# A change to a kernel

A Trainium2 kernel in raw Bass. Each change is traced through the code before it is run; then its result is given, and at the end why.

## The inputs

From the reference program:

~~~python
D_MODEL = 1024
BATCH = 1
SEQ = 256
DEPTH = 1
CONV_C = 1024
CONV_W = 31
FOX_HEADS = 16
FOX_HD = 64
FOX_W = FOX_HEADS * FOX_HD
Q_BLOCK = 128
IN_SPLITS = (CONV_C, CONV_C, FOX_W, FOX_W, FOX_W, FOX_HEADS, D_MODEL, D_MODEL)
IN_COLS = sum(IN_SPLITS)
PEER_HEADS = 8
PEER_NKEYS = 128
PEER_EXPERTS = PEER_NKEYS * PEER_NKEYS
PEER_DK = 256
PEER_TOPK = 16
PEER_CHUNK = 128
EPS = 1e-6
NEG = -1e30
MEM_LEN = 256
MIX_WIDTH = 768
N_BRANCHES = 3
RNN_BLOCKS = 8
RNN_BLOCK = MIX_WIDTH // RNN_BLOCKS
RNN_CONV = 4
LRU_C = 8.0
GLA_HEADS = 4
GLA_DK = MIX_WIDTH // 2 // GLA_HEADS
GLA_DV = MIX_WIDTH // GLA_HEADS
GLA_LOW_RANK = 16
GLA_NORMALIZER = 16.0
GLA_CHUNK = 64
MEM_HEADS = 4
MEM_HEAD_DIM = MIX_WIDTH // MEM_HEADS
D_FF = 3 * D_MODEL
FFN_CONV = 3
IN_SPLITS_2 = (MIX_WIDTH, GLA_HEADS * GLA_DK, GLA_HEADS * GLA_DK, GLA_HEADS * GLA_DV,
             GLA_HEADS * GLA_DV, GLA_LOW_RANK, MEM_HEADS * MEM_HEAD_DIM, N_BRANCHES * D_MODEL)
N_IN = sum(IN_SPLITS_2)
def setup_inputs(seed=0):
    out = dict(first_inputs(seed))
    for name, value in second_inputs(seed + 1).items():
        if name != "x":
            out[name + "_2"] = value
    return out
def setup_inputs(seed=0):
    import zlib
    import numpy as np
    out = dict(_drawn_inputs(seed))
    spreads = {}
    factors = {'norm_mix_2': 3.541,
     'rnn_conv_b_2': 23.264,
     'rg_b_a_2': 200.0,
     'rg_b_x_2': 64.0,
     'gla_b_decay_2': 21.751,
     'gla_norm_2': 8.0,
     'mem_norm_2': 8.0,
     'norm_ffn_2': 12.233,
     'ffn_conv_b_2': 24.776,
     'final_norm_2': 23.399}
    for name, (base, spread) in spreads.items():
        noise = np.random.default_rng([zlib.crc32(name.encode()), seed]).standard_normal(out[name].shape)
        drawn = base * np.exp(spread * noise) if base else spread * noise
        out[name] = __import__('jax').numpy.asarray(drawn.astype(out[name].dtype))
    for name, factor in factors.items():
        out[name] = (out[name] * factor).astype(out[name].dtype)
    return out
~~~

## The kernel

This version passes the check below. Parts that the changes do not touch are left out, as marked.

~~~python
from contextlib import ExitStack
import math
import numpy as np
import concourse.bass as bass
from concourse import mybir
F32 = mybir.dt.float32
F32R = mybir.dt.float32r
BF16 = mybir.dt.bfloat16
U32 = mybir.dt.uint32
ALU = mybir.AluOpType
ACT = mybir.ActivationFunctionType
AX = mybir.AxisListType
P = 128
T = 256
TT = T // P
D = 1024
KD = D // P
# ... lines 18 to 25 left out
HEADS, HD = 16, 64
QB = T // P
PH, NK, DK, TOPK = 8, 128, 256, 16
# ... lines 29 to 39 left out
GH, GDK, GDV, LOW = 4, 96, 192, 16
GCHUNK = 64
# ... lines 42 to 69 left out
        self.index = index
        self.raw = raw
        self.bank = bank
        self.split = split
        self.landing = {}
        self.last = {}
# ... lines 76 to 78 left out
    plan, order = {}, []
# ... lines 80 to 83 left out
        plan[name] = []
# ... lines 85 to 122 left out
def build(nc, t):
    plan, order = plan_chunks()
    ctx = ExitStack()
    with ctx:
        def sb(name, shape, dt=F32):
            return ctx.enter_context(nc.sbuf_tensor(name, shape, dt))
        def sem(name):
            return ctx.enter_context(nc.semaphore(name))
        gemm = [ctx.enter_context(nc.psum_tensor(f"gemm{i}", [P, 512], F32)) for i in range(BANKS)]
        aux = [ctx.enter_context(nc.psum_tensor(f"aux{i}", [P, 512], F32)) for i in range(4)]
        def pair(bank, rows=P):
            return bank[0:rows, :].rearrange("p (n t) -> p n t", n=2)
# ... lines 135 to 183 left out
        sq = carve(KD, T)
        zc = carve(KD, PADC + T)
        zv = carve(KD, T)
# ... lines 187 to 189 left out
        vtok = carve(TT, D)
# ... lines 191 to 197 left out
        ob = carve(KD, T)
        x_sq = zv
        ga = carve(KD, T)
# ... lines 201 to 284 left out
        (params_in, consts, squared, sumsq, stdev, rstd_done, normed, h_ready, h_rounded, h_split,
# ... lines 286 to 289 left out
         ob_ready, mix_ready) = [sem(n) for n in (
# ... lines 291 to 321 left out
        def par(name, col=0, rows=P, n=1):
            c = PCOL[name] + col
            return params[0:rows, c:c + n]
# ... lines 325 to 328 left out
        def moved(eng, chunks):
            for b in sorted({c.bank for c in chunks}):
                eng.wait_ge(evacuated[b], max(c.bank_use for c in chunks if c.bank == b))
# ... lines 332 to 352 left out
        def _(sp):
# ... lines 354 to 357 left out
            def load(c, v, src):
                last = c.last[v]
                if last is not None and last.split is not None:
                    sp.wait_ge(lo_ready[v], last.split + 1)
                elif last is not None:
                    sp.wait_ge(tile_done[v], last.index + 1)
# ... lines 364 to 451 left out
        def _(pe):
            def product(c, m, it=None, x=(h_hi, h_lo), rows=P, ready=None):
                for v in range(2):
                    product_tile(c, v, m, it, x, rows, ready)
            def product_tile(c, v, m, it=None, x=(h_hi, h_lo), rows=P, ready=None):
# ... lines 457 to 463 left out
                out = pair(gemm[c.bank], m)[:, v, :]
# ... lines 465 to 477 left out
            def narrow(c, m, src):
# ... lines 479 to 481 left out
                for k in range(KD):
                    mm = pe.matmul(gemm[c.bank][0:m, 0:T], w[:, k, :], src[:, k, :],
# ... lines 484 to 487 left out
            def by_token(c, x=(h_hi, h_lo)):
                pe.wait_ge(evacuated[c.bank], c.bank_use - 1)
                def part(x, w, v, begins=False, ends=False):
                    for tt in range(TT):
                        for k in range(KD // 2):
                            mm = pe.matmul(pair(gemm[c.bank])[:, tt, :],
# ... lines 494 to 504 left out
            def sum_pair(i, n, src=sq, bank=aux[3]):
# ... lines 506 to 511 left out
            def sum_squares(i, src=sq):
# ... lines 513 to 516 left out
            for j in range(4):
                for c in plan[f"conv_in{j}"]:
                    product(c, P, ready=(h_rounded, h_split, 0, 2) if c.index == 0 else None)
            narrow(plan["f"][0], HEADS, sq)
            for c in plan["q"] + plan["k"]:
                product(c, P)
            for c in plan["v"]:
                by_token(c)
            product(plan["ga"][0], P)
            pe.wait_ge(conv_done, 1)
            for k in range(KD):
                mm = pe.matmul(aux[2][:, 0:T], ones[:, :], zv[:, k, :], start=(k == 0), stop=(k == KD - 1))
            mm.then_inc(mean_ready, 1)
            product(plan["ga"][1], P)
            pe.wait_ge(ln_squared, 2)
# ... lines 532 to 539 stand in the diff
                if u >= 2:
                    pe.wait_ge(scores_moved, u - 1)
                pe.matmul(aux[u % 2][:, 0:nk], qT[lo:lo + HD, h // 2, qb * P:(qb + 1) * P],
                          kT[lo:lo + HD, h // 2, 0:nk], start=True, stop=False)
                pe.matmul(aux[u % 2][:, 0:nk], sel[:, h, :], fc8[:, 0:nk],
                          start=False, stop=True).then_inc(scores_ready, 1)
            def turn_probs(u):
                qb = u % QB
                pe.wait_ge(probs_ready, u + 1)
                if u >= 1:
                    pe.wait_ge(pT_ready, u)
                for kb in range(qb + 1):
                    mm = pe.transpose(aux[2][:, kb * P:(kb + 1) * P], p_sb[:, u % 2, kb * P:(kb + 1) * P],
                                      ident[:, :])
                mm.then_inc(pT_psum, 1)
            def values(u):
# ... lines 556 to 574 stand in the diff
                if u >= 3:
                    values(u - 3)
                for v, at in enumerate((u + 2, u)):
                    if at in GATE_STEPS:
                        product_tile(plan["gb"][GATE_STEPS.index(at)], v, P)
                    if at in CONV_STEPS:
                        if u + 2 == CONV_STEPS[0]:
                            pe.wait_ge(y_split, 2)
                        product_tile(plan["conv_out"][CONV_STEPS.index(at)], v, P, x=(y_hi, y_lo))
            pe.wait_ge(ob_split, KD)
            for c in plan["fox_out"]:
                product(c, P, x=(x_hi, x_lo))
            for i, c in enumerate(plan["mix_out"]):
                product(c, P, x=(y_hi, y_lo), ready=(y_rounded, y_split, 2, 2) if i == 0 else None)
# ... lines 589 to 591 left out
            for c in plan["peer_q"]:
                product(c, P, ready=(h_rounded, h_split, 4, 2) if c is plan["peer_q"][0] else None)
# ... lines 594 to 596 left out
            moved(pe, plan["peer_q"])
# ... lines 598 to 609 left out
            def expert_scores(first, last):
                with pe.Fori(first, last) as it:
                    for c in plan["u"][:BANKS]:
                        product(c, P, it)
# ... lines 614 to 630 left out
            with pe.Fori(0, ITS // 2) as it:
                for s in range(BANKS):
                    gate_planes(0, s, it)
                    product(plan["u"][HALF + s], P, it)
            moved(pe, plan["u"])
            for b in range(4):
                pe.matmul(gemm[b][:, :], zeros[:, :],
                          zeros[:, :].unsqueeze(1).to_broadcast([P, 4, P]), start=True, stop=False,
                          skip_group_check=True)
            def expert_values(c, it):
                for v in range(2):
                    pe.wait_ge(hi_ready[v], it * BANKS + (c.split + 1))
                    steps = ((w_hi, a_hi, a_rounded), (w_hi, a_lo, a_split), (w_lo, a_hi, lo_ready[v]))
                    for w, a, ready in steps:
                        n = c.split + 1 if w is w_lo else c.index - plan["ev"][0].index + 1
                        pe.wait_ge(ready, it * BANKS + n)
                        for d in range(KD):
                            mm = pe.matmul(pair(gemm[d // 2])[:, d % 2, :], w[v][:, d * P:(d + 1) * P],
# ... lines 649 to 656 left out
            for first, last in ((HALF, MEM_NORM), (MEM_NORM, 2 * HALF)):
                with pe.Fori(0, (last - first) // BANKS) as it:
                    for c in plan["ev"][first:first + BANKS]:
                        expert_values(c, it)
                if first == HALF:
                    sum_squares(2, mem_sq)
            for b in range(4):
                pe.matmul(gemm[b][:, :], zeros[:, :],
# ... lines 665 to 667 left out
            for i, c in enumerate(plan["mem_k"]):
                pe.wait_ge(x2_done, c.bank + 1)
                product(c, C96, x=(h_lo, mem_lo))
# ... lines 671 to 676 left out
            for c in plan["z_rnn"]:
                product(c, C96, ready=(h_rounded, h_split, 8, 2) if c is plan["z_rnn"][0] else None)
            narrow(plan["dec"][0], LOW, sq)
            for c in plan["zq"] + plan["zk"]:
                product(c, C96)
            moved(pe, plan["dec"])
            pe.wait_ge(wdec_in, 16)
            for h in range(GH):
                mm = pe.matmul(pair(aux[h // 2], GDK)[:, h % 2, :], wdec[:, h, :], dec, start=True, stop=True)
# ... lines 686 to 698 left out
            def mem_scores(u):
                h, qb = divmod(u, QB)
# ... lines 701 to 744 left out
            for h in range(GH):
                for n in range(NCH):
                    lo, cols = (n % 2) * GCHUNK, slice(n * GCHUNK, (n + 1) * GCHUNK)
# ... lines 748 to 755 left out
            for n in range(NCH - 1):
                lo = (n % 2) * GCHUNK
# ... lines 758 to 773 left out
            def gla_out(h):
                for parity in range(2):
                    lo = parity * GCHUNK
# ... lines 777 to 790 left out
            def gla_sumsq(h):
                pe.wait_ge(o_squared, 2 * h + 2)
                for vh in range(2):
                    mm = pe.matmul(aux[2 * (h % 2)][0:C96, 0:T], ones[0:C96, 0:C96], sq[0:C96, 2 * h + vh, :],
                                   start=(vh == 0), stop=(vh == 1))
                mm.then_inc(o_sumsq, 1)
            for h0 in range(0, GH, 2):
                for i, stage in enumerate((gla_out, gla_sumsq)):
# ... lines 799 to 801 left out
                    product(plan["branch0"][h0 + i], P, x=a_parts, rows=C96)
            for c in plan["gate1"]:
                product(c, P)
            pe.wait_ge(outb_split, 2)
            for c in plan["branch1"]:
                product(c, P, x=b_parts, rows=C96)
            for c in plan["gate2"]:
                product(c, P)
            pe.wait_ge(outc_split, 2)
            for c in plan["branch2"]:
                product(c, P, x=c_parts, rows=C96)
            for i, c in enumerate(plan["out2"]):
                product(c, P, x=m_parts, ready=(m_rounded, m_split, 0, 2) if i == 0 else None)
# ... lines 815 to 817 left out
            for c in plan["up"][:BANKS]:
                product(c, P, ready=(h_rounded, h_split, 12, 2) if c is plan["up"][0] else None)
            with pe.Fori(1, KF // BANKS) as it:
                for c in plan["up"][:BANKS]:
                    product(c, P, it)
            moved(pe, plan["up"])
            for i, c in enumerate(plan["down"]):
                pr, g = divmod(i, 3)
                pe.wait_ge(ffn_split, KD * (g + 1) if pr == 0 else KF)
                for v in range(2):
                    for w, x, ready in ((w_hi, f_hi, hi_ready), (w_hi, f_lo, hi_ready), (w_lo, f_hi, lo_ready)):
                        pe.wait_ge(ready[v], c.split + 1)
                        for k in range(KD):
                            mm = pe.matmul(pair(aux[pr])[:, v, :], w[v][:, k * P:(k + 1) * P], x[:, g * KD + k, :],
# ... lines 832 to 836 left out
                if pr and g == 1:
                    sum_pair(6, pr - 1, bank=gemm[0])
            sum_pair(6, 3, bank=gemm[0])
        @block.scalar
        def _(act):
            def squares(src, dst=sq, ready=None):
                act.activation(root[:, :], epsc[:, :], ACT.Sqrt)
                for n in range(4):
# ... lines 845 to 847 left out
                    act.activation(dst[:, part, :], src[:, part, :], ACT.Square).then_inc(squared, 1)
            def deviation(i, bank=aux[3]):
# ... lines 850 to 852 left out
                act.activation(std[:, :], bank[:, 0:T], ACT.Sqrt, bias=epsc[:, :],
                               scale=1.0 / D).then_inc(stdev, 1)
            def round_h(j):
                for q in range(4):
                    part = slice(2 * q, 2 * q + 2)
                    act.wait_ge(h_ready, 4 * j + q + 1)
                    act.activation(h_hi[:, part, :], sq[:, part, :], ACT.Copy).then_inc(h_rounded, 1)
            def round_parts(dst, src, signal, parts=2):
                n = KD // parts
                for i in range(parts):
                    act.activation(dst[:, n * i:n * i + n, :], src[:, n * i:n * i + n, :], ACT.Copy).then_inc(signal, 1)
# ... lines 864 to 866 left out
            def round_tile(c, v, it=0):
# ... lines 868 to 872 left out
                act.activation(w_hi[v][0:rows, 0:n], raw[c.raw][v][0:rows, 0:n], ACT.Copy).then_inc(hi_ready[v], 1)
            ahead = [0]
            def look_ahead(upto, tiles=2):
                end = min(2 * upto + tiles, 2 * len(order))
                for n in range(ahead[0], end):
                    c, v = order[n // 2], n % 2
                    if c.split is not None:
                        round_tile(c, v)
                ahead[0] = max(ahead[0], end)
            def evacuate(c, out, src, func=ACT.Copy, **kw):
                look_ahead(c.index + 1)
                taken(act, c)
                act.activation(out, src, func, **kw).then_inc(evacuated[c.bank], 1)
            act.wait_ge(consts, 1)
            squares(xres, ready=lambda n: act.wait_ge(x_in[n], 16))
            look_ahead(0)
            deviation(0)
            round_h(0)
            for j in range(4):
                gc, vc = plan[f"conv_in{j}"]
                evacuate(gc, sig[:, 2 * j:2 * j + 2, :], pair(gemm[gc.bank]), ACT.Sigmoid)
                evacuate(vc, zc[:, 2 * j:2 * j + 2, PADC:], pair(gemm[vc.bank]))
            fchunk = plan["f"][0]
            act.wait_ge(params_in, 16)
            evacuate(fchunk, fy, gemm[fchunk.bank][0:HEADS, 0:T], ACT.Identity, bias=par("fox_bf", rows=HEADS))
            for i, c in enumerate(plan["q"]):
                evacuate(c, qT[:, 2 * i:2 * i + 2, :], pair(gemm[c.bank]))
            for i, c in enumerate(plan["k"]):
                evacuate(c, kT[:, 2 * i:2 * i + 2, :], pair(gemm[c.bank]))
            for i, c in enumerate(plan["v"]):
                evacuate(c, vtok[:, :, i * CW:(i + 1) * CW], pair(gemm[c.bank]))
            act.wait_ge(f_abs, 1)
# ... lines 905 to 914 stand in the diff
                part = slice(4 * half, 4 * half + 4)
                act.activation(sq[:, part, :], zv[:, part, :], ACT.Square).then_inc(ln_squared, 1)
            gate_raw(1)
# ... lines 918 to 930 stand in the diff
                if u >= 2:
                    act.wait_ge(pT_psum, u - 1)
                act.activation(p_sb[:, u % 2, 0:nk], s_sb[:, u % 2, 0:nk], ACT.Exp, bias=nmax[:, u:u + 1],
                               accum_out=rsum[:, u:u + 1]).then_inc(exp_done, 1)
            def copy_turned(u):
                nk = (u % QB + 1) * P
                act.wait_ge(pT_psum, u + 1)
                if u >= 2:
                    act.wait_ge(pv_done, u - 1)
                act.activation(pT_sb[:, u % 2, 0:nk], aux[2][:, 0:nk], ACT.Copy).then_inc(pT_ready, 1)
            UNITS = HEADS * QB
            for u in range(UNITS + 4):
# ... lines 943 to 949 stand in the diff
                if u == CONV_STEPS[0] - 6:
                    act.wait_ge(conv_act, 1)
                    round_parts(y_hi, zv, y_rounded)
                if 2 <= u < UNITS + 2:
                    copy_turned(u - 2)
                if u >= 7 and u % 4 == 3:
                    i = (u - 7) // 4
                    act.activation(x_hi[:, i, :], ob[:, i, :], ACT.Copy).then_inc(ob_rounded, 1)
                for steps, name in ((GATE_STEPS, "gb"), (CONV_STEPS, "conv_out")):
                    for tile, at in ((1, u + 1), (2, u - 1)):
                        if at in steps:
                            look_ahead(plan[name][steps.index(at)].index + 1, tile)
                if u - 1 in GATE_STEPS:
                    gate_raw(4 + GATE_STEPS.index(u - 1))
            act.activation(gb, gb, ACT.Sigmoid).then_inc(gates_on, 1)
            act.wait_ge(tile_done[1], plan["conv_out"][-1].index + 1)
            for i in range(4):
                part = slice(2 * i, 2 * i + 2)
                look_ahead(plan["fox_out"][i].index + 1)
                act.wait_ge(mix_ready, i + 1)
                act.activation(y_hi[:, part, :], ga[:, part, :], ACT.Copy).then_inc(y_rounded, 1)
            def added(name):
                def ready(n):
                    look_ahead(plan[name][n].index + 1)
                    moved(act, plan[name][n:n + 1])
# ... lines 975 to 978 left out
            for i, c in enumerate(plan["peer_q"]):
                evacuate(c, qp[:, 2 * i:2 * i + 2, :], pair(gemm[c.bank]))
            for g in range(TT * 4):
                tt, h0 = divmod(4 * g, HALVES)
                act.wait_ge(keys_scored, g + 1)
                act.activation(ks[:, tt, h0:h0 + 4, :], aux[g % 4][:, :].rearrange("p (h n) -> p h n", h=4),
                               ACT.Copy).then_inc(keys_moved, 1)
            def gelu(c, plane, it):
                taken(act, c, it)
                act.activation(act_peer[:, plane, :], pair(gemm[c.bank]),
                               ACT.Gelu_apprx_tanh).then_inc(evacuated[c.bank], 1)
            def gelus(first, last):
                with act.Fori(first, last) as it:
# ... lines 992 to 994 left out
            def round_acts(c, plane, it=0):
                act.wait_ge(tile_done[1], it * BANKS + (c.index - 1))
                act.activation(a_hi[:, c.raw, :, :], act_peer[:, plane, :], ACT.Copy).then_inc(a_rounded, 1)
            def value_steps(first, its):
                with act.Fori(0, its) as it:
                    for s in range(first, first + BANKS):
# ... lines 1001 to 1007 left out
            def last_value_steps(first):
                for s in range(first, min(first + BANKS, P // 2 - 1)):
# ... lines 1010 to 1013 left out
            look_ahead(plan["u"][0].index)
# ... lines 1015 to 1035 left out
            look_ahead(plan["mem_k"][0].index)
            squares(xres, ready=lambda n: act.wait_ge(x2_done, n + 1))
            mem_k = plan["mem_k"]
            for i, c in enumerate(mem_k):
                evacuate(c, mk[:, 2 * i:2 * i + 2, :], pair(gemm[c.bank], C96))
                if i == 0:
                    deviation(3)
                    look_ahead(mem_k[2].index)
# ... lines 1044 to 1048 left out
            for i, c in enumerate(plan["mem_v"]):
                evacuate(c, mv[:, :, i * CW:(i + 1) * CW], pair(gemm[c.bank]))
# ... lines 1051 to 1053 left out
            act.activation(lam[2], lam[1], ACT.Ln, bias=1.0).then_inc(lam_ln, 1)
            act.wait_ge(pads2, 1)
            for i, c in enumerate(plan["z_rnn"]):
                evacuate(c, zr[:, 2 * i:2 * i + 2, RNN_CONV - 1:], pair(gemm[c.bank], C96))
            c = plan["dec"][0]
            evacuate(c, dec, gemm[c.bank][0:LOW, 0:T])
            for name, dst in (("zq", zq), ("zk", zk)):
                for i, c in enumerate(plan[name]):
                    evacuate(c, dst[:, 2 * i:2 * i + 2, :], pair(gemm[c.bank], GDK))
            act.wait_ge(dec_psum, 1)
            for h in range(GH):
                act.activation(gy[:, h, :], pair(aux[h // 2], GDK)[:, h % 2, :], ACT.Identity,
                               bias=par("gla_b_decay_2", h, GDK)).then_inc(gla_y, 1)
# ... lines 1067 to 1069 left out
            act.activation(emg, eg, ACT.Ln, bias=1.0).then_inc(gla_soft, 1)
            for i, c in enumerate(plan["zv"]):
                evacuate(c, vg[:, :, i * CW:(i + 1) * CW], pair(gemm[c.bank]))
            for h in range(K96):
# ... lines 1074 to 1078 left out
                act.activation(rg[:, h, :], bank[:, 0, :], ACT.Sigmoid, bias=par("rg_b_a_2", h, C96)).then_inc(rg_moved, 1)
                act.activation(ig[:, h, :], bank[:, 1, :], ACT.Sigmoid, bias=par("rg_b_x_2", h, C96)).then_inc(rg_moved, 1)
# ... lines 1081 to 1086 left out
            def mem_copy(u):
                h, qb = divmod(u, QB)
# ... lines 1089 to 1091 left out
                act.activation(mpT[:, :, qb * P:(qb + 1) * P],
                               aux[2][:, 0:MEM].rearrange("p (m q) -> p m q", m=TT), ACT.Copy).then_inc(mpT_moved, 1)
            def gla_decays():
                act.wait_ge(gla_sum, 2)
                last = gl.rearrange("p h (n i) -> p (h n) i", i=GCHUNK)[:, :, GCHUNK - 1]
# ... lines 1097 to 1099 left out
                act.activation(decay.rearrange("p h n -> p (h n)"), last, ACT.Exp, scale=1.0 / 16).then_inc(gla_exp, 1)
# ... lines 1101 to 1110 left out
            for u in range(MH * QB + 2):
                if u < MH * QB:
                    mem_exp(u)
                if u >= 3 and u % 2:
# ... lines 1115 to 1117 left out
                    act.activation(out_c[:, 2 * h:2 * h + 2, :], pair(aux[3], C96), ACT.Copy).then_inc(mo_moved, 1)
# ... lines 1119 to 1127 left out
            for tt in range(TT):
                act.wait_ge(kend_psum, tt + 1)
                act.activation(kendT[:, tt].rearrange("p h d -> p (h d)"), aux[tt][:, 0:GH * GDK],
                               ACT.Copy).then_inc(kend_moved, 1)
            act.wait_ge(gla_scored, 1)
            act.activation(sT, aux[2][:, :].rearrange("p (h n i) -> p h n i", h=GH, n=TT),
                           ACT.Copy).then_inc(gla_scores_moved, 1)
            act.wait_ge(ig_used, 1)
            for i, c in enumerate(plan["zg"]):
                look_ahead(c.index + 1)
                taken(act, c)
                act.activation(sg[:, 2 * i:2 * i + 2, :], pair(gemm[c.bank], C96), ACT.Sigmoid).then_inc(sg_sig, 1)
            moved(act, plan["gate0"])
            act.activation(gate, gate, ACT.Sigmoid).then_inc(gate0_on, 1)
# ... lines 1142 to 1157 left out
            for h0 in range(0, GH, 2):
                for h in (h0, h0 + 1):
                    for parity in range(2):
                        bank = aux[2 * (h % 2) + parity][0:C96, 0:T].rearrange("p (v n i) -> p v n i", v=2, n=TT)
                        act.wait_ge(o_psum, 2 * h + parity + 1)
                        act.activation(by_parity(out_b, h, parity), bank, ACT.Copy).then_inc(o_moved, 1)
                        act.activation(by_parity(sq, h, parity), bank, ACT.Square).then_inc(o_squared, 1)
# ... lines 1165 to 1178 left out
            for i in range(4):
# ... lines 1180 to 1182 left out
                act.activation(x_hi[:, part, :], merged[:, part, :], ACT.Copy).then_inc(m_rounded, 1)
# ... lines 1184 to 1187 left out
            def up_to_sbuf(c, b, n, it=0):
# ... lines 1189 to 1191 left out
                act.activation(ub[:, b, :, 2:], pair(gemm[c.bank]), ACT.Copy).then_inc(evacuated[c.bank], 1)
# ... lines 1193 to 1195 left out
            def ffn_round(b, n):
                act.wait_ge(ffn_act, n + 1)
                plane = slice(n, n + 1) if isinstance(n, int) else bass.ds(n, 1)
                act.activation(f_hi[:, plane, :].rearrange("p a t -> p (a t)"), ffp[:, b, :],
                               ACT.Copy).then_inc(ffn_rounded, 1)
            def up_step(s, n, it=0, first=False):
                c = plan["up"][s]
                round_tile(order[c.index + 1], 0, it)
                if not first:
                    ffn_gelus((s + 1) % 2, n - 1)
                round_tile(order[c.index + 1], 1, it)
                if not first:
                    ffn_round((s + 1) % 2, n - 1)
                up_to_sbuf(c, s % 2, n, it)
            for s in range(BANKS):
                up_step(s, s, first=(s == 0))
# ... lines 1212 to 1217 left out
            def down_added(n):
                look_ahead(plan["down"][3 * n + 2].index + 1)
                act.wait_ge(x4_done, n + 1)
            squares(xres, ready=down_added)
            deviation(6, gemm[0])
        @block.vector
        def _(dve):
            count = [0]
            def step(ins):
                count[0] += 1
                ins.then_inc(dve_step, 1)
# ... lines 1229 to 1231 left out
            def normalise(i, src, dst, gain, step_tiles=KD, beside=None):
# ... lines 1233 to 1235 left out
                for k in range(KD):
                    ins = dve.scalar_tensor_tensor(dst[:, k, :], src[:, k, :], par(gain, k), rstd[:, :],
                                                   ALU.mult, ALU.mult)
                    if k % step_tiles == step_tiles - 1:
                        ins.then_inc(normed, 1)
                    if k % 2 and beside:
                        beside(k // 2)
            def normalise_split(i, j, gain):
# ... lines 1244 to 1246 left out
                def rest(q):
# ... lines 1248 to 1251 left out
                    dve.tensor_tensor(h_lo[:, part, :], sq[:, part, :], h_hi[:, part, :],
                                      ALU.subtract).then_inc(h_split, 1)
                for k in range(KD):
                    ins = dve.scalar_tensor_tensor(sq[:, k, :], xres[:, k, :], par(gain, k), rstd[:, :],
                                                   ALU.mult, ALU.mult)
                    if k % 2:
                        ins.then_inc(h_ready, 1)
# ... lines 1259 to 1262 left out
            def rest_parts(dst, src, part_hi, rounded, split, parts=2):
                n = KD // parts
                for i in range(parts):
                    part = slice(n * i, n * i + n)
                    dve.wait_ge(rounded, i + 1)
                    dve.tensor_tensor(dst[:, part, :], src[:, part, :], part_hi[:, part, :],
                                      ALU.subtract).then_inc(split, 1)
            def add_to_residual(name):
                for i, c in enumerate(plan[name]):
                    taken(dve, c)
                    part = xres[:, 2 * i:2 * i + 2, :]
                    dve.tensor_tensor(part, part, pair(gemm[c.bank]), ALU.add).then_inc(evacuated[c.bank], 1)
# ... lines 1275 to 1277 left out
            for j in range(4):
                moved(dve, plan[f"conv_in{j}"])
# ... lines 1280 to 1282 left out
                for w in range(CONV_W):
                    for k in (2 * j, 2 * j + 1):
                        tap = par("conv_w", k * CONV_W + w)
                        if w == 0:
                            step(dve.tensor_scalar(zv[:, k, :], zc[:, k, 0:T], tap, par("conv_b", k),
                                                   ALU.mult, ALU.add))
                        else:
                            settle(1)
                            step(dve.scalar_tensor_tensor(zv[:, k, :], zc[:, k, w:w + T], tap, zv[:, k, :],
                                                          ALU.mult, ALU.add))
            settle()
            dve.tensor_copy(rrec[0:1, 0:1], ones[0:1, 0:1]).then_inc(conv_done, 1)
            moved(dve, plan["f"])
# ... lines 1296 to 1299 left out
            step(dve.tensor_tensor_scan(fc, keep[0:HEADS, 1:2].to_broadcast([HEADS, T]), fa, 0.0, ALU.mult, ALU.add))
            settle()
            dve.tensor_scalar(fc8, fc, -math.sqrt(HD), None, ALU.mult).then_inc(c_ready, 1)
            dve.wait_ge(mean_ready, 1)
            for k in range(KD):
                ins = dve.scalar_tensor_tensor(zv[:, k, :], aux[2][:, 0:T], -1.0 / D, zv[:, k, :], ALU.mult, ALU.add)
            ins.then_inc(centered, 1)
            dve.wait_ge(ln_std, 1)
            step(dve.reciprocal(rstd[:, :], std[:, :]))
            settle()
# ... lines 1310 to 1320 stand in the diff
                dve.wait_ge(scores_ready, u + 1)
                if u >= 2:
                    dve.wait_ge(exp_done, u - 1)
                dve.scalar_tensor_tensor(s_sb[:, u % 2, 0:nk], aux[u % 2][:, 0:nk], HD ** -0.5,
                                         mask[:, T - nk:T], ALU.mult, ALU.add).then_inc(scores_moved, 1)
                dve.wait_ge(scores_moved, u + 1)
                dve.tensor_reduce(nmax[:, u:u + 1], s_sb[:, u % 2, 0:nk], AX.X, ALU.max,
                                  negate=True).then_inc(negmax_ready, 1)
            def divide(u):
                nk = (u % QB + 1) * P
                dve.wait_ge(exp_done, u + 1)
                step(dve.reciprocal(rrec[:, u:u + 1], rsum[:, u:u + 1]))
                settle()
                dve.tensor_scalar(p_sb[:, u % 2, 0:nk], p_sb[:, u % 2, 0:nk], rrec[:, u:u + 1], None,
                                  ALU.mult).then_inc(probs_ready, 1)
            UNITS = HEADS * QB
# ... lines 1337 to 1342 stand in the diff
                    rest_parts(y_lo, zv, y_hi, y_rounded, y_split)
                if u >= 9 and u % 4 == 1:
                    i = (u - 9) // 4
                    dve.wait_ge(ob_rounded, i + 1)
                    dve.tensor_tensor(x_lo[:, i, :], ob[:, i, :], x_hi[:, i, :], ALU.subtract).then_inc(ob_split, 1)
                if u - 1 in CONV_STEPS:
                    i = CONV_STEPS.index(u - 1)
# ... lines 1350 to 1355 stand in the diff
                dve.wait_ge(ob_rounded, i + 1)
                dve.tensor_tensor(x_lo[:, i, :], ob[:, i, :], x_hi[:, i, :], ALU.subtract).then_inc(ob_split, 1)
            dve.wait_ge(gates_on, 2)
            def mix_rest(i):
                part = slice(2 * i, 2 * i + 2)
                dve.wait_ge(y_rounded, 2 + i + 1)
                dve.tensor_tensor(y_lo[:, part, :], ga[:, part, :], y_hi[:, part, :], ALU.subtract).then_inc(y_split, 1)
            for i, c in enumerate(plan["fox_out"]):
                taken(dve, c)
                a, b = ga[:, 2 * i:2 * i + 2, :], gb[:, 2 * i:2 * i + 2, :]
                dve.tensor_tensor(b, b, pair(gemm[c.bank]), ALU.mult).then_inc(evacuated[c.bank], 1)
                moved(dve, [c, plan["conv_out"][i]])
                dve.tensor_tensor(a, a, b, ALU.add).then_inc(mix_ready, 1)
# ... lines 1369 to 1372 left out
            moved(dve, plan["mix_out"])
# ... lines 1374 to 1389 left out
            for tt in range(TT):
# ... lines 1391 to 1397 left out
                step(dve.tensor_tensor(cand.rearrange("p h (a b) -> p h a b", a=TOPK),
                                       topv[:, :, 0].unsqueeze(3).to_broadcast([P, PH, TOPK, TOPK]),
                                       topv[:, :, 1].unsqueeze(2).to_broadcast([P, PH, TOPK, TOPK]), ALU.add))
# ... lines 1401 to 1409 left out
                for f, e in ((0, e1), (1, e2)):
# ... lines 1411 to 1417 left out
                    step(dve.tensor_reduce(e[:, tt], eq, AX.X, ALU.add))
# ... lines 1419 to 1422 left out
            for tt in range(TT):
                ins = dve.tensor_tensor(sc[:, tt], sc[:, tt], grec[:, tt].unsqueeze(2).to_broadcast([P, PH, TOPK]),
                                        ALU.subtract)
            ins.then_inc(topk_done, 1)
            dve.wait_ge(gate_exp, 1)
            step(dve.tensor_reduce(gsum.rearrange("p t h -> p (t h)"), sc.rearrange("p t h k -> p (t h) k"),
                                   AX.X, ALU.add))
# ... lines 1430 to 1435 left out
            for n, (dst, done) in enumerate(((e1T, planes_used[0]), (e2T, planes_used[1]), (gT, routed))):
                dve.wait_ge(routed_psum, n + 1)
                dve.tensor_copy(dst, aux[n][:, 0:T]).then_inc(done, 1)
# ... lines 1439 to 1446 left out
            def hots(half, s, it):
# ... lines 1448 to 1456 left out
                for part in range(3):
                    ins = dve.tensor_tensor(hot1[:, b, part], hot, along(gate_parts[:, part, tokens], P // 2), ALU.mult)
                ins.then_inc(hots_ready[b], 1)
# ... lines 1460 to 1496 left out
            for b in range(BANKS):
                dve.wait_ge(experts_done, b + 1)
                part = xres[:, 2 * b:2 * b + 2, :]
                dve.tensor_tensor(part, part, pair(gemm[b]), ALU.add).then_inc(x2_done, 1)
# ... lines 1501 to 1522 left out
            for h0 in range(0, K96, 2):
                moved(dve, [plan["z_rnn"][h0 // 2]])
                for w in range(RNN_CONV):
                    for h in (h0, h0 + 1):
# ... lines 1527 to 1532 left out
                        ins = dve.scalar_tensor_tensor(xr[:, h, :], zr[:, h, w:w + T], tap, xr[:, h, :],
# ... lines 1534 to 1536 left out
                        else:
                            ins.then_inc(rnn_conv, 1)
# ... lines 1539 to 1543 left out
            for h in range(GH):
                ins = dve.tensor_tensor_scan(gl[:, h, :], keep[0:GDK, :], gy[:, h, :], 0.0, ALU.mult, ALU.add)
            ins.then_inc(gla_sum, 1)
# ... lines 1547 to 1577 left out
            def one_minus():
                dve.wait_ge(tanh_ready, 1)
                dve.scalar_tensor_tensor(rg, rt, 1.0, rg, ALU.add, ALU.mult).then_inc(w_ready, 1)
            def recur():
# ... lines 1582 to 1585 left out
                for h in range(K96):
                    ins = dve.tensor_tensor_scan(out_a[:, h, :], ra[:, h, :], ig[:, h, :], 0.0, ALU.mult, ALU.add)
                ins.then_inc(rnn_done, 1)
# ... lines 1589 to 1596 left out
            for i, c in enumerate(plan["zg"]):
                dve.wait_ge(sg_sig, i + 1)
                part = sg[:, 2 * i:2 * i + 2, :]
                dve.tensor_tensor(part, part, pair(gemm[c.bank], C96), ALU.mult).then_inc(evacuated[c.bank], 1)
            dve.wait_ge(gla_exp, 4)
            for n in range(NCH - 1):
                for half in range(2):
# ... lines 1604 to 1609 left out
                    for i in range(2):
                        h = 2 * half + i
                        dve.wait_ge(states_done, 2 if n == 1 else 2 + h + 1)
                        dve.scalar_tensor_tensor(states[:, h, n, :], states[:, h, n - 1, :], decay[:, h, n:n + 1],
                                                 bank[0:GDK, i * GDV:(i + 1) * GDV],
                                                 ALU.mult, ALU.add).then_inc(states_done, 1)
            def merge(b, i):
# ... lines 1617 to 1620 left out
                if b == 0:
                    dve.tensor_tensor(m, g, pair(gemm[c.bank]), ALU.mult).then_inc(evacuated[c.bank], 1)
                    return
                dve.tensor_tensor(g, g, pair(gemm[c.bank]), ALU.mult).then_inc(evacuated[c.bank], 1)
# ... lines 1625 to 1627 left out
                dve.tensor_tensor(m, m, g, ALU.add).then_inc(merge_done, 1)
# ... lines 1629 to 1661 left out
            def ffn_convolve(s, n, it=0):
                b = s % 2
                dve.wait_ge(evacuated[plan["up"][s].bank], it + plan["up"][s].bank_use)
                for w in range(3):
                    for v in range(2):
# ... lines 1667 to 1669 left out
                        if w == 0:
                            at = j + PCOL["ffn_conv_b_2"]
                            bias = params[:, at:at + 1] if isinstance(n, int) else params[:, bass.ds(at, 1)]
                            ins = dve.tensor_scalar(uc[:, b, v, :], ub[:, b, v, 0:T], tap, bias, ALU.mult, ALU.add)
                        else:
                            dve.wait_ge(dve_step, n * 4 + (settled + 2 * w + v - 1))
                            ins = dve.scalar_tensor_tensor(uc[:, b, v, :], ub[:, b, v, w:w + T], tap,
                                                           uc[:, b, v, :], ALU.mult, ALU.add)
                        if w < 2:
                            ins.then_inc(dve_step, 1)
                        elif v == 1:
                            ins.then_inc(ffn_conv, 1)
# ... lines 1682 to 1704 left out
            for pr in range(4):
# ... lines 1706 to 1708 left out
                dve.tensor_tensor(part, part, pair(aux[pr]), ALU.add).then_inc(x4_done, 1)
# ... lines 1710 to 1730 left out
    for name, first in (("q", Q0), ("k", K0), ("ga", GA0), ("gb", GB0)):
# ... lines 1732 to 1742 left out
    for name, first, n in (("z_rnn", Z_RNN, MW), ("zq", Z_Q, GH * GDK), ("zk", Z_K, GH * GDK), ("zmq", Z_MQ, MW),
                           ("zg", Z_G, MW)):
# ... lines 1745 to 1779 left out
~~~

## The check

Each version is built for the chip and then run in the instruction-level simulator with its race detector on. The run must end, and the outputs must be finite and agree with the reference within bounds. A version can fail by a data race, a semaphore race, a deadlock, NaN or inf, wrong values, a read of memory that it has not written, or a refusal by the build. The simulator fills memory that was never written with NaN and refuses most reads of bytes that still belong to an earlier tile. The race detector takes semaphore waits and drains, with what follows from them, as order. Queue order serves between TensorE's matmuls and transposes, except in the row-tile case below; on another engine it does not order a compute instruction's write after an earlier compute instruction's read, whatever the distance. It also counts as data races, when nothing orders them, two engines on one PSUM bank and 32-partition quadrant, reads included; two matmuls from different row tiles of one tiling mode into one bank and quadrant; and two Pool instructions in which different Q7 cores both read or both write the same 16 partitions, the cores being counted from each operand's start partition. A wait on an engine's compute instruction covers its earlier compute instructions. Most reads of SBUF or PSUM bytes last written under another tensor's name are refused, padding included.

## Change 1, to the kernel above

~~~diff
--- before.py
+++ after.py
@@ -532,8 +532,7 @@
             for k in range(KD):
                 mm = pe.matmul(aux[3][:, 0:T], ones[:, :], sq[:, k, :], start=(k == 0), stop=(k == KD - 1))
             mm.then_inc(ln_sumsq, 1)
-            for c in plan["ga"][2:]:
-                product(c, P)
+            product(plan["ga"][2], P)
             def scores(u):
                 h, qb = divmod(u, QB)
                 lo, nk = (h % 2) * HD, (qb + 1) * P
@@ -556,19 +555,23 @@
                 h, qb = divmod(u, QB)
                 lo = (h % 2) * HD
                 pe.wait_ge(pT_ready, u + 1)
-                if u % 4 == 0 and u:
-                    pe.wait_ge(ob_ready, u // 4)
+                two = u // 4
+                if u % 4 == 0 and two >= 2:
+                    pe.wait_ge(ob_ready, two - 1)
                 for kb in range(qb + 1):
-                    mm = pe.matmul(aux[3][lo:lo + HD, qb * P:(qb + 1) * P], vtok[:, kb, h * HD:(h + 1) * HD],
+                    mm = pe.matmul(pair(aux[3])[lo:lo + HD, two % 2, qb * P:(qb + 1) * P], vtok[:, kb, h * HD:(h + 1) * HD],
                                    pT_sb[:, u % 2, kb * P:(kb + 1) * P], start=(kb == 0), stop=(kb == qb))
                 mm.then_inc(pv_done, 1)
             pe.wait_ge(consts, N_CONSTS)
             moved(pe, plan["q"] + plan["k"] + plan["v"])
             pe.wait_ge(c_ready, 1)
+            scores(0)
+            scores(1)
+            product(plan["ga"][3], P)
             pe.wait_ge(ln_std, 1)
             UNITS = HEADS * QB
             for u in range(UNITS + 3):
-                if u < UNITS:
+                if 2 <= u < UNITS:
                     scores(u)
                 if 2 <= u < UNITS + 2:
                     turn_probs(u - 2)
@@ -905,10 +908,10 @@
             act.activation(fe, fa, ACT.Exp).then_inc(f_exp, 1)
             act.wait_ge(f_exp, 1)
             act.activation(fl, fe, ACT.Ln, bias=1.0).then_inc(f_soft, 1)
-            def gate_raw(i):
+            def gate_raw(i, func=ACT.Copy):
                 c = (plan["ga"] + plan["gb"])[i]
                 dst = ga if i < 4 else gb
-                evacuate(c, dst[:, 2 * (i % 4):2 * (i % 4) + 2, :], pair(gemm[c.bank]))
+                evacuate(c, dst[:, 2 * (i % 4):2 * (i % 4) + 2, :], pair(gemm[c.bank]), func)
             gate_raw(0)
             act.wait_ge(centered, 1)
             for half in range(2):
@@ -918,13 +921,21 @@
             act.wait_ge(ln_sumsq, 1)
             act.wait_ge(rstd_done, 1)
             act.activation(std[:, :], aux[3][:, 0:T], ACT.Sqrt, bias=epsc[:, :], scale=1.0 / D).then_inc(ln_std, 1)
-            for i in range(2, 4):
-                gate_raw(i)
-            for k in range(KD):
-                act.wait_ge(ln_scaled, k + 1)
-                act.activation(sq[:, k, :], zv[:, k, :], ACT.Sigmoid, bias=par("conv_ln_b", k)).then_inc(ln_sig, 1)
-            moved(act, plan["ga"])
-            act.activation(ga, ga, ACT.Sigmoid).then_inc(gates_on, 1)
+            moved(act, plan["ga"][:2])
+            act.activation(ga[:, 0:4, :], ga[:, 0:4, :], ACT.Sigmoid).then_inc(gates_on, 1)
+            def norm_gate(first, last):
+                for k in range(first, last):
+                    act.wait_ge(ln_scaled, k + 1)
+                    act.activation(sq[:, k, :], zv[:, k, :], ACT.Sigmoid,
+                                   bias=par("conv_ln_b", k)).then_inc(ln_sig, 1)
+            look_ahead(plan["ga"][2].index + 1)
+            norm_gate(0, 3)
+            gate_raw(2, ACT.Sigmoid)
+            look_ahead(plan["ga"][3].index + 1, 1)
+            norm_gate(3, 6)
+            look_ahead(plan["ga"][3].index + 1)
+            norm_gate(6, KD)
+            gate_raw(3, ACT.Sigmoid)
             def exponent(u):
                 nk = (u % QB + 1) * P
                 act.wait_ge(negmax_ready, u + 1)
@@ -943,7 +954,7 @@
                 if u >= 7 and u % 4 == 3:
                     i = (u - 7) // 4
                     act.wait_ge(pv_done, 4 * i + 4)
-                    act.activation(ob[:, i, :], aux[3][:, 0:T], ACT.Copy).then_inc(ob_ready, 1)
+                    act.activation(ob[:, i, :], pair(aux[3])[:, i % 2, :], ACT.Copy).then_inc(ob_ready, 1)
                     act.wait_ge(ob_ready, i + 1)
                 if u < UNITS:
                     exponent(u)
@@ -1310,11 +1321,6 @@
             for k in range(KD):
                 dve.scalar_tensor_tensor(zv[:, k, :], zv[:, k, :], par("conv_ln_g", k), rstd[:, :],
                                          ALU.mult, ALU.mult).then_inc(ln_scaled, 1)
-            for k in range(KD):
-                dve.wait_ge(ln_sig, k + 1)
-                ins = dve.scalar_tensor_tensor(zv[:, k, :], zv[:, k, :], par("conv_ln_b", k), sq[:, k, :],
-                                               ALU.add, ALU.mult)
-            ins.then_inc(conv_act, 1)
             def move_scores(u):
                 qb = u % QB
                 nk = (qb + 1) * P
@@ -1337,6 +1343,12 @@
             for u in range(UNITS + 1):
                 if u < UNITS:
                     move_scores(u)
+                if u == 1:
+                    for k in range(KD):
+                        dve.wait_ge(ln_sig, k + 1)
+                        ins = dve.scalar_tensor_tensor(zv[:, k, :], zv[:, k, :], par("conv_ln_b", k), sq[:, k, :],
+                                                       ALU.add, ALU.mult)
+                    ins.then_inc(conv_act, 1)
                 if u:
                     divide(u - 1)
                 if u == CONV_STEPS[0] - 4:
@@ -1350,6 +1362,7 @@
                     c = plan["conv_out"][i]
                     taken(dve, c)
                     dve.wait_ge(gates_on, 1)
+                    moved(dve, plan["ga"][2:])
                     part = ga[:, 2 * i:2 * i + 2, :]
                     dve.tensor_tensor(part, part, pair(gemm[c.bank]), ALU.mult).then_inc(evacuated[c.bank], 1)
             for i in range((UNITS - 9) // 4 + 1, KD):
~~~

### Trace

1. The diff, in order.
- PE: `product(plan["ga"][2], P)` replaces the loop over `ga[2:]`.
- PE `values`: the output moves from `aux[3][lo:lo+HD, ...]` to `pair(aux[3])[lo:lo + HD, two % 2, ...]`. The `ob_ready` wait becomes `two - 1`, and only from `two >= 2`.
- PE: `scores(0)`, `scores(1)` and `product(plan["ga"][3], P)` now stand before the `ln_std` wait, and the unit loop scores from u=2.
- ACT: `gate_raw` gains `func`. Sigmoid covers `ga[:, 0:4, :]` in place and is fused into the evacuation of ga 2 and 3. The `ln_sig` sigmoids are interleaved with `look_ahead`.
- ACT unit loop: `ob` is read from `pair(aux[3])[:, i % 2, :]`.
- DVE: the `conv_act` block moves from before the unit loop to u == 1.
- DVE: `moved(dve, plan["ga"][2:])` is added before the conv_out multiply.

2. Early scores. `scores(0)` and `scores(1)` write aux[0] and aux[1], and the `u >= 2` wait does not apply to them. The printed LayerNorm sums use aux[2] and aux[3]. Their operands are covered by the `consts`, `moved(q+k+v)` and `c_ready` waits, which stay in front. DVE raises `c_ready` before it waits on `mean_ready`, so this wait depends on nothing later on PE. In the loop, `scores(2)` waits `scores_moved >= 1`. Units 0 and 1 are issued once each, so `scores_ready` still reaches u+1 at unit u. This closes.

3. Could ga[3] behind the scores deadlock? `gate_raw(1)` looks ahead to the tiles of ga[2], and PE issues product ga[2] before the scores. ACT then waits `ln_sumsq` and `rstd_done`, both earlier, and raises `ln_std`. `look_ahead(plan["ga"][2].index + 1)` rounds the two tiles of ga[3]; any reuse wait there concerns tiles up to ga[2], which PE already has. `look_ahead(plan["ga"][3].index + 1, 1)` rounds one tile of the next chunk, needing at most ga[3]'s first tile, and PE gets there without waiting on ACT's norm work. The body of `round_tile` is partly left out, but the printed order contains no cycle.

4. LayerNorm handshake. DVE issues eight `ln_scaled` increments after `ln_std`, then `move_scores(0)` and `move_scores(1)`. Those need `scores_ready` 1 and 2, which PE gives without any DVE result later than `c_ready`. At u == 1, DVE waits `ln_sig` 1 to 8. ACT produces all eight before `exponent(0)`, needing only `ln_scaled` and, for its look-ahead, ga[3]. `divide(0)` comes after that block and waits `exp_done >= 1`, which ACT reaches afterwards. No cycle. Whether `s_sb` shares bytes with `sq` or `zv` depends on lines left out, so no finding is taken from it.

5. Gates. `gates_on` reaches 1 after `ga[:, 0:4, :]`, and 2 after gb. Planes 4 to 7 get Sigmoid at evacuation. Does DVE read planes 4 to 7 only after that? `moved(dve, plan["ga"][2:])` waits the bank counts that `gate_raw(2)` and `gate_raw(3)` raise. All eight planes get exactly one Sigmoid, so the values are kept. ACT's in-place pass waits `moved(act, plan["ga"][:2])`. Closed.

6. The aux[3] bank. It is `[P, 512]` F32, 2048 bytes per partition, one bank. `pair` splits it into columns 0-255 and 256-511, so both halves lie in the same bank.
- u=0..3: two=0, columns 0-255, h=0 and 1, partitions 0-63 and 64-127.
- u=4: two=1, h=2, lo=0, columns 256-383, partitions 0-63. No `ob_ready` wait, because `two >= 2` is false.
- u=8: two=2, waits `ob_ready >= 1`, columns 0-127.
- u=60: two=15 would be the case past the end; UNITS is 32, so the last pair is two=7, u=28, waiting `ob_ready >= 6`.
The byte reuse is right: pair two overwrites the half of pair two-2, whose copy has finished.

7. Does anything order ACT's read of pair 0 against PE's `values(4)`? ACT at loop u=7 has i=0: `act.wait_ge(pv_done, 4 * i + 4)` means 4, satisfied by `values(3)`. It then reads all 128 partitions of columns 0-255 and raises `ob_ready` to 1. It does not wait for `pv_done` 5, so the read is not placed after `values(4)`.

8. The other direction. PE at loop u=7 issues `scores(7)`, `turn_probs(5)`, `values(4)`.
- `scores(7)` waits `scores_moved >= 6`. DVE's `move_scores(5)` needs `exp_done >= 4`, which is `exponent(3)`.
- `turn_probs(5)` waits `probs_ready >= 6`, from `divide(5)`, which needs `exp_done >= 6`: `exponent(5)`, in ACT's loop 5. It also waits `pT_ready >= 5`.
- `values(4)` waits `pT_ready >= 5`. That is `copy_turned(4)`, at ACT's loop u=6, since `copy_turned(u - 2)` runs there.
All of these precede ACT's loop-7 `ob` copy. None waits on it or on anything after it, and the gate or conv tiles interleaved in PE's earlier trips come no later than its loop 6. So PE's write to aux[3], partitions 0-63, and ACT's read of aux[3], partitions 0-127, are unordered.

9. Do disjoint columns save it? The Trainium skill's PSUM page says that two engines on one bank and 32-partition quadrant collide even at different addresses, reads included, and the check counts it as a data race. The partitions overlap in quadrants 0 and 1. The old wait `ob_ready, u // 4` put the copy before `values(4)`; the new one lets it go. In a middle trip, `values(16)` (two=4) waits `ob_ready >= 3`, while ACT's copy of i=3 is unordered with it in the same way.

10. Accumulation bits. Each group of `values` starts and stops within consecutive matmuls, so a start that clears the bank's bits harms no open group, and finished data stays. No wrong value comes from this.

11. Weighing. Scores, gates and LayerNorm close on their printed waits. The half-bank double buffering keeps bytes apart but leaves a PE write and an ACT read in one bank and quadrant with no wait between them, from pair 1 on. The missing order does not depend on timing. The forecast is a data race reported on aux[3], first between `values(4)` and the copy of `ob[:, 0, :]`.

Verdict before the run: it fails with a data race (chance of passing: 3 in 100).

### Result

The version failed with a data race.

~~~text
PsumBankConflict: PSUM bank conflict (core 0): PE WRITE(aux3) and the earlier Activation READ(aux3) both use PSUM bank 7, partitions 0-31, and nothing orders them: the earlier instruction is Activation instruction #116 and engine PE is only synchronized with Activation instructions through #114.
Prior Instruction I-11032 : ACT Activation wait:S[pv_done]>=4 out=[dt.float32@big_set+24064:[[32768, 128], [1, 256]]] in=[dt.float32@aux3_set:[[512, 128], [1, 256]], 0, 1, 0] func=ActivationFunctionType.Copy  update:S[ob_ready]++1
Current Instruction I-3183 :  PE Matmult wait:S[pT_ready]>=5 out=[dt.float32@aux3_set+256:[[512, 64], [1, 128]]] in=[dt.float32@big_set+23552:[[32768, 128], [1, 128]], dt.float32@big_set+12656:[[32768, 128], [1, 64]]] start_tensor_calc=True stop_tensor_calc=True tile_size=(128, 64) tile_position=(0, 0)  update:S[pv_done]++1
~~~

## Trying a fix

Steps 8 and 9 found this: PE's write, `pT_ready>=5` at `aux3_set+256`, is `values(4)`; Activation #116, `pv_done>=4`, is the copy of `ob[:, 0, :]`; both use bank 7, partitions 0-31. `values` must wait for the preceding pair's copy, since no printed bank is free.

~~~diff
--- before.py
+++ after.py
@@ -557,6 +557,6 @@
                 pe.wait_ge(pT_ready, u + 1)
                 two = u // 4
-                if u % 4 == 0 and two >= 2:
-                    pe.wait_ge(ob_ready, two - 1)
+                if u % 4 == 0 and two:
+                    pe.wait_ge(ob_ready, two)
                 for kb in range(qb + 1):
                     mm = pe.matmul(pair(aux[3])[lo:lo + HD, two % 2, qb * P:(qb + 1) * P], vtok[:, kb, h * HD:(h + 1) * HD],
~~~

`values(4 * two)` now waits for `ob_ready` at `two`, raised by the copy of the preceding pair, so PE and ACT alternate on the bank. That copy needs only `pv_done` at `4 * two`, from earlier PE trips, so no cycle arises. The early scores, fused sigmoids and half-bank selection stay. The remaining risk is a fault in the later conv_out steps or left-out lines that the first stop hid. Chance of passing: 91 in 100.

The patched version passed the check.

The pass confirms that the restored wait orders the bank's two engines in the simulator; the patched version was not run on a chip. It cures the fault and gives up the overlap of `values(4 * two)` with the preceding copy, so the kept half selection no longer serves one. "needs only `pv_done`" is false: the copy of `ob[:, 0, :]` also follows `copy_turned(4)`, which waits `pT_psum` >= 5, still from an earlier PE trip.

## Why change 1 failed

The deciding rule stands in the check and on the Trainium skill's PSUM page: two engines on one bank and 32-partition quadrant conflict, reads included, whatever the columns. Before the change, `pe.wait_ge(ob_ready, u // 4)` protected the copy. A chip is exposed too: the PSUM page reports a hardware error and mostly wrong data for colliding reads. No run shows whether these two accesses overlap in time on a chip.

The trace in hindsight. The forecast was right. Steps 7 to 9 decided it; 6 supplied the layout. Step 4 is false in "needing only `ln_scaled` and, for its look-ahead, ga[3]": `gate_raw(2, ACT.Sigmoid)` stands between `norm_gate(0, 3)` and `norm_gate(3, 6)`, so the later `ln_sig` increments also follow the evacuation of ga[2]. PE issues that product before the scores, so still no cycle appears. Also false in step 4 is that PE gives `scores_ready` 1 and 2 "without any DVE result later than `c_ready`": PE waits `ln_squared` >= 2 before the scores, and ACT raises that count only after DVE's `centered`, which follows `c_ready`. DVE raises `centered` before `move_scores(0)`, so this makes no cycle either. Step 3 rested on the left-out bodies of `round_tile` and `product_tile`, and step 4 left the placement of `s_sb` open. The patched version keeps the early scores, the fused gates and the moved `conv_act` block and passes, which settles those doubts for the simulator.

To carry over. When a PSUM tile is double-buffered by halves and the writer's wait for the reader is relaxed, check that the two engines' accesses lie in different banks or different 32-partition quadrants, or that another wait still orders them, because disjoint columns of one bank do not separate two engines.
